# A change to a kernel

A Trainium2 kernel in Tile. Each change is traced through the code before it is run; then its result is given, and at the end why.

## The inputs

From the reference program:

~~~python
D_MODEL = 1024
BATCH = 1
SEQ = 256
DEPTH = 2
GRID_W = 64
CTX_LEN = 256
N_MIXERS = 3
CHUNK = 64
CONV_K = 3
Q_BLOCK = 128
ROPE_BASE = 10000.0
EPS = 1e-6
ADA_CHUNKS = 6
GDN_HEADS = 8
GDN_HEAD_K = 128
GDN_HEAD_V = 128
GDN_KW = GDN_HEADS * GDN_HEAD_K
GDN_VW = GDN_HEADS * GDN_HEAD_V
GDN_IN = 2 * GDN_KW + 2 * GDN_VW + 4 * GDN_HEADS
SSD_INNER = 2 * D_MODEL
SSD_HEAD_DIM = 64
SSD_HEADS = SSD_INNER // SSD_HEAD_DIM
SSD_GROUPS = 8
SSD_STATE = 128
SSD_GN = SSD_GROUPS * SSD_STATE
SSD_CONV_CH = SSD_INNER + 2 * SSD_GN
SSD_IN = SSD_INNER + SSD_CONV_CH + 2 * SSD_HEADS
MLA_HEADS = 16
MLA_NOPE = 64
MLA_ROPE = 32
MLA_V = 64
MLA_Q_RANK = 768
MLA_KV_RANK = 256
MLA_IN = MLA_Q_RANK + MLA_KV_RANK + MLA_ROPE
N_EXPERTS = 16
EXPERT_FF = 1024
EC_CAPACITY = 2
kernel_name = "hybrid_gdn_ssd_mla_ecmoe_diffusion_trunk"
F32 = jnp.float32
~~~

The reference program's inputs, by name, type and shape:

~~~text
x: float32 [1, 256, 1024]
c: float32 [1, 1024]
ctx: float32 [1, 256, 1024]
c_ctx: float32 [1024]
ada_w: float32 [2, 1024, 6144]
ada_b: float32 [2, 6144]
norm1_g: float32 [2, 1024]
norm2_g: float32 [2, 1024]
router_w: float32 [2, 1024, 16]
moe_w_gate: float32 [2, 16, 1024, 1024]
moe_w_up: float32 [2, 16, 1024, 1024]
moe_w_down: float32 [2, 16, 1024, 1024]
gdn_w_in: float32 [1, 1024, 4128]
gdn_conv_w: float32 [1, 3, 3072]
gdn_a_log: float32 [1, 2, 8]
gdn_dt_bias: float32 [1, 2, 8]
gdn_norm_g: float32 [1, 128]
gdn_w_out: float32 [1, 1024, 1024]
ssd_w_in: float32 [1, 1024, 6208]
ssd_conv_w: float32 [1, 3, 4096]
ssd_conv_b: float32 [1, 4096]
ssd_a_log: float32 [1, 2, 32]
ssd_dt_bias: float32 [1, 2, 32]
ssd_d: float32 [1, 32]
ssd_norm_g: float32 [1, 2048]
ssd_w_out: float32 [1, 2048, 1024]
mla_w_in: float32 [0, 1024, 1056]
mla_q_norm_g: float32 [0, 768]
mla_w_uq: float32 [0, 768, 1536]
mla_kv_norm_g: float32 [0, 256]
mla_w_ukv: float32 [0, 256, 2048]
mla_w_out: float32 [0, 1024, 1024]
final_norm_g: float32 [1024]
~~~

## The kernel

This version passes the check below. Parts that the changes do not touch are left out, as marked.

~~~python
from collections import deque
from contextlib import ExitStack
from itertools import chain
import concourse.bass as bass
import concourse.tile as tile
from concourse import mybir
from concourse._compat import with_exitstack
FT = mybir.dt.float32
FR = mybir.dt.float32r
BF = mybir.dt.bfloat16
FH = mybir.dt.float16
I32 = mybir.dt.int32
U32 = mybir.dt.uint32
AF = mybir.ActivationFunctionType
OP = mybir.AluOpType
AX = mybir.AxisListType
EPS = 1e-6
D = 1024
T = 256
KD = D // 128
# ... lines 21 to 27 stand in the diff
        o += [(k, 2 * q + j) for k, q in ((1, p), (0, p - lag)) if 0 <= q < 8 for j in range(2)]
    return o
SSD_ORDER = ssd_order(4)
SOW = 10
LAG = 4
XT = 2
ZT = 2
WP = ()
R2 = 0
AH = 2
TK0 = 1
TK1 = 3
W0 = 4
W1 = 32
WT0 = 0
WT1 = 4
WB0 = 0
WB1 = 4
XA = 4
EH = 2
EN = 1
QL = 0
Y1 = 3
JS = 6
PUMP1 = (2,4,6,7,10,11,13,14,14,14)
WS = 24
W2 = 6
JG = 3
AG = [(0, 2), (0, 3), (0, 4), (0, 5)]
AV = []
AS = [(1, 0), (1, 1), (1, 2), (1, 3)]
RL = 1
Y2 = 1
Y3 = 1
TK = 2
TZ = 2
TQ = 2
TV = 2
YG = 0
AN = 16
DV = (9,11,13,15)
def bc(ap, n):
    shape = list(ap.shape)
    return ap.unsqueeze(len(shape)).to_broadcast(shape + [n])
def mid(ap, n):
    shape = list(ap.shape)
    return ap.unsqueeze(1).to_broadcast(shape[:1] + [n] + shape[1:])
def chan(k):
    return slice(256 * (k // 2) + k % 2, 256 * (k // 2 + 1), 2)
def at(t, off, *dims):
    v = t[:, 0]
    return bass.AP(tensor=v.tensor, offset=v.offset + off, ap=[list(v.ap[0])] + [list(d) for d in dims])
def rows128(ap):
    return ap.rearrange("a (r p) -> (a r) p", p=128)
class Trunk:
    def __init__(self, ctx, tc, io, out):
        self.tc, self.nc, self.io, self.out = tc, tc.nc, io, out
        self.const = ctx.enter_context(tc.tile_pool(name="const", bufs=1))
        self.units = ctx.enter_context(tc.tile_pool(name="units", bufs=UNITS))
        self.work = ctx.enter_context(tc.tile_pool(name="work", bufs=2))
        self.psum = ctx.enter_context(tc.tile_pool(name="psum", bufs=8, space=bass.MemoryType.PSUM))
        self.dram = ctx.enter_context(tc.tile_pool(name="dram", bufs=1, space=bass.MemoryType.DRAM))
        self.flip = 0
        self.lanes = {}
    def u(self, shape, name, dt=FT):
        return self.units.tile(shape, dt, tag="unit", name=name)
    def cu(self, shape, name, dt=FT):
        return self.work.tile(shape, dt, tag="cu", name=name, bufs=4)
    def w4(self, shape, name, dt=FT):
        return self.work.tile(shape, dt, tag="w4", name=name, bufs=3)
    def ps(self, name="ps"):
        return self.psum.tile([128, 512], FT, tag="ps", name=name)
    def block(self, name, second=True):
        ts = [self.work.tile([128, n], FT, tag=f"block{n}", name=name, bufs=1) for n in BLOCKS[:2 if second else 1]]
        at = [0, 0]
        def carve(*shape, parts=128, dt=FT):
            n = 1
            for s in shape:
                n *= s
            words = n if dt not in (BF, FH) else (n + 1) // 2
# ... lines 108 to 137 left out
    def tick(self, n=1, lanes=None):
        for _ in range(n):
            for q in [self.lanes[l] for l in (lanes or self.lanes) if l in self.lanes]:
                while q:
                    try:
                        next(q[0])
# ... lines 144 to 212 left out
        for nh in range(2):
# ... lines 214 to 224 left out
        for nh in range(2):
# ... lines 226 to 337 left out
        for nh in range(2):
# ... lines 339 to 412 left out
            ws["tiles"][c0] = t
# ... lines 414 to 417 left out
        return ws["tiles"][c // 256 * 256][:, :, c % 256:c % 256 + 128]
    def split(self, it, dve=None, hi=None):
# ... lines 420 to 437 left out
    def pipeline(self, items, hT):
        N = len(items)
        if "wr" not in items[0]:
            self.split(items[0])
        for i in range(N + 4):
            for j in range(i + 1, min(i + 1 + items[min(i, N - 1)].get("ahead", 1), N)):
                if "wr" not in items[j]:
                    self.split(items[j])
# ... lines 446 to 643 left out
    def gdn_invert(self, TT):
# ... lines 645 to 718 left out
        for m in (a, b, a, b, a, b, a, b, a, b):
            next(m)
# ... lines 721 to 897 left out
        on = lambda n: o.rearrange("p (g n) c -> p g n c", n=4)[:, :, n, :]
        c = self.work.tile([128, 2, 4 * len(ns)], FT, tag=f"on{s}", name="on", bufs=1)
# ... lines 900 to 914 left out
        yield
    def gdn_gate(self, o, zt, t, hp):
        p = self.ps()
        for g in range(2):
            for n in range(2):
                self.tr(p[:, (g * 2 + n) * 128:(g * 2 + n + 1) * 128], o[:, (hp * 2 + g) * 4 + 2 * t + n, :])
        pv = p.rearrange("p (g n h i) -> p g h n i", n=2, h=2, i=64)
        v3 = lambda ap: ap.rearrange("p (n i) -> p n i", i=64)
        for g in range(2):
            for h in range(2):
                k = (hp * 2 + g) * 2 + h
                yield k, pv[:, g, h], v3(zt[:, k, t * 128:t * 128 + 128]), v3
    def gdn_resid(self, X, t, nh, pp, g1):
        nc = self.nc
        c = slice(nh * 512, (nh + 1) * 512)
        g = self.cu([128, 512], "go")
        nc.vector.tensor_tensor(g, pp, g1[:, c], op=OP.mult)
        nc.vector.tensor_tensor(X[:, t, c], X[:, t, c], g, op=OP.add)
    def gdn_out_ctx(self, o, zd, w, get):
        nc = self.nc
        zt = self.u([128, 8, T], "zt")
        nc.sync.dma_start(zt, zd[:, :, T:2 * T])
        yT = self.u([128, 8, T], "yT")
        X, g1 = get(1)
        def ys(t):
            for hp in range(2):
                for k, y, z, v3 in self.gdn_gate(o, zt, t, hp):
                    nc.vector.scalar_tensor_tensor(v3(yT[:, k, t * 128:t * 128 + 128]), y, self.gng, z,
                                                   op0=OP.mult, op1=OP.mult)
        ys(0)
        yield
        late = iter(())
        for t in range(2):
            q = t * 128
            rt = {}
            for nh in range(2):
                pp = self.ps("pp")
                c = slice(nh * 512, (nh + 1) * 512)
                for k in range(8):
                    self.mm(pp, yT[:, k, q:q + 128], w[k // 2][:, k % 2, c], start=k == 0, stop=k == 7)
                    if k % 4 == 3:
                        next(late, None)
                        yield
                if nh == 0 and t == 0:
                    ys(1)
                self.gdn_resid(X, t, nh, pp, g1[:, 1])
            late = chain(late, self.route_half(1, t, X, 0, rt), self.route_half(1, t, X, 1, rt))
        yield from late
    def gdn_wsplit(self, w, ws):
        nc = self.nc
        for j in range(4):
            ws.append((self.u([128, 2, 1024], "wH", FR), self.u([128, 2, 1024], "wL", FR)))
            nc.scalar.activation(ws[j][0], w[j], AF.Copy)
        for j in range(4):
            nc.vector.tensor_tensor(ws[j][1], w[j], ws[j][0].bitcast(FT), op=OP.subtract)
            yield
    def gdn_out_lat(self, o, zd, ws, split, get):
        nc = self.nc
        zt = self.u([128, 8, T], "zt")
        nc.sync.dma_start(zt, zd[:, :, 0:T])
        y = [self.u([128, 8, T], f"y{n}", FR) for n in "HL"]
        X, g1 = get(0)
        def ys(t):
            c = slice(t * 128, t * 128 + 128)
            for hp in range(2):
                tmp = self.cu([128, 4, 128], "yt")
                for k, yy, z, v3 in self.gdn_gate(o, zt, t, hp):
                    nc.vector.scalar_tensor_tensor(v3(tmp[:, k % 4]), yy, self.gng, z, op0=OP.mult, op1=OP.mult)
                H, L = (y[n][:, hp * 4:hp * 4 + 4, c] for n in range(2))
                nc.scalar.activation(H, tmp, AF.Copy)
                nc.vector.tensor_tensor(L, tmp, H.bitcast(FT), op=OP.subtract)
        acc = [[None, None], [None, None]]
        def mms(t, nh, js):
            if js[0] == 0:
                acc[t][nh] = self.ps("acc")
            for j in js:
                for kk in range(2):
                    k = 2 * j + kk
                    for a, b in ((0, 0), (0, 1), (1, 0)):
                        self.mm(acc[t][nh], y[a][:, k, t * 128:(t + 1) * 128], ws[j][b][:, kk, nh * 512:(nh + 1) * 512],
# ... lines 995 to 1010 stand in the diff
                mms(t, nh, (2,))
                if nh:
                    yield
        for t in range(2):
            rt = {}
            for nh in range(2):
                for j in range(JG, 4):
                    mms(t, nh, (j,))
                    next(late, None)
                    yield
                self.gdn_resid(X, t, nh, acc[t][nh], g1[:, 0])
                late = chain(late, self.route_half(0, t, X, nh, rt))
        yield from late
    def moe_consts(self):
        nc, c = self.nc, self.const
        self.rw = c.tile([128, 2, KD, NE], FT, name="rw")
        self.rc = c.tile([128, 2, NE], FT, name="rc")
        self.aff = c.tile([128, 2, 2, NE], FT, name="aff")
        self.rst2 = c.tile([128, 4], FT, name="rst2")
        self.route_load(0)
        for i in range(2):
            for ap, src in ((self.ada_b[i][:, 24:40], self.io["ada_b"][i, 3072:5120]), (self.n2g[i], self.io["norm2_g"][i])):
                nc.gpsimd.dma_start(ap.rearrange("p (h k) -> p h k", k=2), src.rearrange("(h p k) -> p h k", p=128, k=2))
        self.tok = c.tile([128, 2], FT, name="tok")
        nc.gpsimd.iota(self.tok, pattern=[[128, 2]], base=0, channel_multiplier=1,
                       allow_small_or_imprecise_dtypes=True)
        self.iota = c.tile([128, 512], FH, name="iota")
        nc.gpsimd.iota(self.iota, pattern=[[1, 512]], base=0, channel_multiplier=0,
                       allow_small_or_imprecise_dtypes=True)
        self.sel1 = c.tile([16, 128], BF, name="sel1")
        nc.gpsimd.memset(self.sel1, 1.0)
    def moe_stream(self, i, wide):
        self.stream, self.taken, self.ahead, self.issued, self.wide = [], 0, deque(), 0, wide
        for e in range(NE + 1):
            for nm in ("moe_w_gate", "moe_w_up", "moe_w_down"):
                n = e - (nm == "moe_w_down")
                for h in range(4 if 0 <= n < NE else 0):
                    w, q = self.io[nm][i, n], slice(h * 256, (h + 1) * 256)
                    if e == NE:
                        self.stream.append((w[:, q], KD))
                    else:
                        self.stream.append((w[q], 2))
    def pump(self, n):
        while self.issued < min(self.taken + n, len(self.stream)):
            src, kk = self.stream[self.issued]
            if kk == KD:
                w = self.u([128, KD, 256], "ew")
                for h in range(4):
                    self.nc.sync.dma_start(w[:, 2 * h:2 * h + 2], src[h * 256:(h + 1) * 256].rearrange("(p k) n -> p k n", k=2))
                t = [w[:, k] for k in range(kk)]
            elif self.issued == self.wide:
                src = src.rearrange("(p k) n -> p k n", k=2)
                t = [self.w4([128, 1024], "ew4") for _ in range(kk)]
                for k in range(kk):
                    self.nc.sync.dma_start(t[k], src[:, k])
            else:
                w = self.u([128, kk, 1024], "ew")
                self.nc.sync.dma_start(w, src.rearrange("(p k) n -> p k n", k=2))
                t = [w[:, k] for k in range(kk)]
            self.ahead.append(t)
            self.issued += 1
    def take(self):
        self.taken += 1
        return self.ahead.popleft()
    def moe_block(self, i, ns):
        nc = self.nc
        B = self.block("moeblk")
        self.mb = dict(g2=B(512), hT=[B(512), B(512)],
                       rows=B(3, 2, 4))
        self.mt = [dict(vi=B(2, 32, parts=32), idx=B(32, parts=16, dt=U32), tt=B(2, 32, parts=32),
                        bdi=B(NE, 32, parts=16, dt=BF)) for _ in range(ns)]
        for mt in self.mt:
            nc.gpsimd.memset(mt["vi"], 0.0)
    def moe_gates(self, i, ns):
        nc = self.nc
        R = 32 * ns
        CT = 128 // R
        FB = 256 // CT
        gb = self.w4([128, KD, R], "gb")
        for s in range(ns):
# ... lines 1091 to 1218 left out
    def moe_choice(self, s):
        i, ns, xsT = self.mx
        top = self.route_top(s, ns)
        next(top)
# ... lines 1223 to 1228 left out
    def moe_first(self, X):
# ... lines 1230 to 1232 left out
        next(gates, None)
        next(top)
        next(gates, None)
# ... lines 1236 to 1245 left out
        next(top, None)
    def moe(self, X, tail=None, after=None, early=None):
# ... lines 1248 to 1350 left out
        _, _, er, tg = next(pieces(e))
# ... lines 1352 to 1375 left out
    def scatter(self, X, ns, ys, oh, c, after=None):
# ... lines 1377 to 1667 left out
    def ssd_out(self, st, X):
# ... lines 1669 to 1688 left out
        for j in range(JS):
            if j + 2 < 8:
                ws.append(self.ssd_wsplit(st, j + 2))
            self.pump(next(pumps))
# ... lines 1693 to 1703 left out
        for t in range(2):
            rt = {}
            for nh in range(2):
                self.pump(next(pumps))
                for j in range(JS, 8):
                    mms(j, t, (nh,))
                    if j % 2 or JS > 4:
                        next(late, None)
# ... lines 1712 to 1738 left out
    def run(self):
# ... lines 1740 to 1742 left out
        items = next(gdn)
# ... lines 1744 to 1770 left out
        self.split(first[0])
# ... lines 1772 to 1776 left out
        for n in range(1, 3):
            self.split(first[n], n % 2)
        for k in range(2, 8):
            turn(k)
        for r in range(4):
            if r < 3:
                rs = self.ada_qmm(aq[r + 1])
            if r == 0:
                for n in range(3, 5):
                    self.split(first[n], n % 2)
# ... lines 1787 to 1814 left out
        next(gx)
# ... lines 1816 to 1820 left out
        for n in PUMP0:
            next(gx, None)
# ... lines 1823 to 1830 left out
        def early():
            ssd = self.ssd(X[0])
            ahead.extend((ssd, next(ssd)))
            for it in ahead[1][:EH]:
                self.split(it, hi=self.nc.gpsimd.tensor_copy)
# ... lines 1836 to 1850 left out
        for it in first[EH:]:
            self.split(it)
# ... lines 1853 to 1864 left out
        for k in range(KD + 1):
# ... lines 1866 to 1880 left out
            if k in (3, 6):
                self.split(items[3 + k // 3])
# ... lines 1883 to 1927 left out
~~~

## The check

Each version is built for the chip and then run in the instruction-level simulator with its race detector on. The run must end, and the outputs must be finite and agree with the reference within bounds. A version can fail by a data race, a semaphore race, a deadlock, NaN or inf, wrong values, a read of memory that it has not written, or a refusal by the build. The simulator fills memory that was never written with NaN and refuses most reads of bytes that still belong to an earlier tile. Tile gives a tile its slot at its first write; tiles of one tag take their slots in the order in which the code first writes them, while other ready work may be reordered; a deadlock over slots is found when the kernel is built.

## Change 1, to the kernel above

~~~diff
--- before.py
+++ after.py
@@ -21,7 +21,7 @@
 NE = 16
 UNITS = 21
 BLOCKS = (1600, 1024)
-PUMP0 = (8, 8, 8, 11, 12, 14, 14, 14, 14, 18, 18, 18, 18, 18)
+PUMP0 = (6, 7, 8, 11, 12, 14, 14, 14, 14, 18, 18, 18, 18, 18)
 def ssd_order(lag):
     o = []
     for p in range(8 + lag):
@@ -995,16 +995,16 @@
                                 start=k == 0 and a + b == 0, stop=k == 7 and a == 1)
         ys(0)
         next(split)
+        yield
         next(split)
-        yield
         for t in range(2):
             for nh in range(2):
                 mms(t, nh, (0, 1))
                 if t == 0 and nh == 0:
                     ys(1)
+                yield
+                if t + nh < 2 and nh >= t:
                     next(split)
-                    next(split)
-                yield
         late = iter(())
         for t in range(2 if JG > 2 else 0):
             for nh in range(2):
~~~

### Trace

1. Hunk one alters `PUMP0`: entries one and two go from 8, 8 to 6, 7. This touches the argument presumably given to `pump`, hence when "ew" tiles (tag "unit", 21 slots; one entry in tag "w4") are first written. Hunk two, in `gdn_out_lat`, moves the first `yield` between the two opening `next(split)` calls. The same hunk, in the t/nh loop, moves the `yield` before the split step and replaces two steps after `ys(1)` by one under `if t + nh < 2 and nh >= t`. It touches the `wL` writes and the life of `w[j]`.

2. What does each `next(split)` do? In `gdn_wsplit` the first call allocates all eight tiles, issues four `nc.scalar.activation(ws[j][0], w[j], AF.Copy)`, then writes `ws[0][1]` and yields. Calls two, three and four write `ws[1][1]`, `ws[2][1]` and `ws[3][1]`. A fifth call would raise StopIteration.

3. How many calls does the new code make? Two stand before the loop. In the loop: (0,0) gives 0 < 2 and 0 >= 0, so it steps. (0,1) gives 1 < 2 and 1 >= 0, so it steps. (1,0) fails at 0 >= 1. (1,1) fails at 2 < 2. The total is four, as before, so the generator does not run out and no `wL` is left unwritten.

4. Is each `ws[j][1]` written before its first read? `mms(0, 0, (0, 1))` reads L0 and L1; L1 now comes after the first `yield`, but still ahead of this call in program order. L2 is written after the (0,0) yield and L3 after the (0,1) yield. The first read of index 2 is `mms(t, nh, (2,))` in the next loop, since JG = 3; index 3 is read in `range(JG, 4)`. All four writes precede them.

5. Does the yield count move the driver? Before: one plus four in these lines. After: one plus four. Later yields are unchanged, so the fourteen trips over `PUMP0` meet the same phases. After the last conditional step no yield is pending, and (1,1) still ends in a yield.

6. Could slots of tag "unit" run into a cycle? Each is [128, 2, 1024] fp32 or an equal 8 KiB per partition. The driver body after `next(gx, None)` is left out; taking the printed `next(gx)` as the first yield and `pump(n)` after each trip, counts can be compared for y (2), H (4), L, w and stream tiles. Old trip one: L2 and L3 written, w released, then 8 stream entries: 2 + 4 + 4 + 8 = 18. New trip one: 2 + 4 + 2 + two w + 6 = 16, `zt` being releasable after `ys(1)`.

7. Trip two, new: L2 needs a slot while w[2] is still held: 2 + 4 + 3 + 2 + 6 = 17. Then w[2] is releasable and seven entries stand: 2 + 4 + 3 + 1 + 7 = 17. Trip three: L3 is written with w[3] held: 2 + 4 + 4 + 1 + 7 = 18. Then w[3] goes and the pump of 8 gives 18. The smaller entries 6 and 7 offset the longer-held w tiles, so the old peak of 18 is not passed. From trip three on, the state equals the old one, and entries 11, 12, 14 and 18 meet the same set.

8. Does delaying L1 past the first yield hurt? At that yield the old code held L1; the new one holds w[1] without L1. That is no more than the old count. Writing L1 later needs one slot for a moment, just as L2 did in the old code at that same trip. Lines between are left out, but their allocations see no higher occupancy.

9. Could the smaller pump starve `take`, or move the w4 entry badly? `pump` uses `while self.issued < ...`, so the third value, 8, catches up in the same stream order. No printed `take` lies in these trips. If `wide` is 6 or 7, its two w4 tiles are written a trip or two later, before the routing chain `late` begins.

10. Are PSUM and operands changed? `acc[t][nh]` is still allocated at js[0] == 0, `ys(1)` follows the same `mms`, and the start and stop flags are untouched. The subtract is the same VectorE instruction on SBUF, and Tile orders its tile accesses with semaphores.

11. The riskiest new access is the L3 write with w[3] and seven stream tiles live; it is closed by the reduced `PUMP0` entries, which keep 18 as the peak. Values follow the same arithmetic. The forecast is a pass, with a small remainder for slot deadlock in the unprinted driver.

Verdict before the run: it passes the check (chance of passing: 91 in 100).

### Result

The version passed the check. It also gave the right result on a Trainium2 chip.

## Why change 1 passed

A near version deadlocked:

~~~text
DeadlockException: Deadlock detected!
Tile wL_3926 (needed by I-4050, InstTensorTensor from kernel.py::969) is waiting for a slot of tag 'unit' of pool 'units' (bufs=21); all of that tag's slots are held by X_3422, X_3893, ew_4034, ew_4036, ew_4038, ew_4040, ew_4042, ew_4044, ew_4046, ew_4048, g1_3397, gwo_2706, gwo_2708, wH_3919, wH_3922, wH_3925, wH_3928, wL_3920, wL_3923, yH_3891, yL_3892.
If the tiles on a line above must be live at the same time, raise bufs= for their tag or give some of them another tag.
  line 1924, in kernel: with _tile.TileContext(nc) as tc:
~~~

From that version to this one:

~~~diff
--- before.py
+++ after.py
@@ -22,5 +22,5 @@
 UNITS = 21
 BLOCKS = (1600, 1024)
-PUMP0 = (8, 8, 8, 11, 12, 14, 14, 14, 14, 18, 18, 18, 18, 18)
+PUMP0 = (6, 7, 8, 11, 12, 14, 14, 14, 14, 18, 18, 18, 18, 18)
 def ssd_order(lag):
     o = []
~~~

The tightest place is a slot of tag `unit` for the last two `wL` tiles. They are now written after pumped weights have taken slots.

The near version differs only in keeping the first two `PUMP0` entries at 8, 8. Its message lists 21 holders: two `X`, one `g1`, `yH` and `yL`, four `wH`, two `wL`, two `gwo` and eight `ew`. The third `wL` finds no slot. Likely the two `gwo` are `w[2]` and `w[3]`, each freed only once its subtract `nc.vector.tensor_tensor(ws[j][1], w[j], ...)` is done. The `ew` tiles were placed ahead of that write.

With entry 6 the same set is 19, so the third `wL` makes 20. One `gwo` then goes, and entry 7 brings the count back to 20. The fourth `wL` makes exactly 21; the last `gwo` goes, and entry 8 makes 21 again. These steps assume one trip per entry, with the driver body left out.

The deciding rule is the code's `UNITS = 21` with a slot given at first write, as the message shows. Four split steps remain, each ahead of the `mms` that reads its tile.

The trace in hindsight. Steps 6 and 7 decided it: shorter pump entries make room for the `gwo` tiles held longer. Steps 6, 7 and 11 leave out two `X` and one `g1`. "keep 18 as the peak" is therefore 21 of 21, with no spare slot; the relative comparison stands. Step 5's "no yield is pending" is false: after the conditional step at (0,1), the yields of (1,0) and (1,1) still follow.

Steps 6 to 8 guessed at the left-out driver. The message supports the guess, with eight `ew` held before the third `wL`. Step 9's doubt about `wide` being 6 or 7 also closes if those eight are stream entries 0 to 7, since all hold `unit` slots.

To carry over. When a generator step that writes a pool tile and frees its source moves past a yield where prefetches take slots of the same tag, count every holder of that tag at each delayed write, long-lived tiles included, and compare with the slot count.
